# A change to a kernel

A Trainium2 kernel in Tile. Each change is traced through the code before it is run; then its result is given, and at the end why.

## The inputs

From the reference program:

~~~python
D_MODEL = 1024
BATCH = 1
SEQ = 512
DEPTH = 1
NSA_HEADS = 8
NSA_HEAD_DIM = 64
NSA_KV_GROUPS = 2
NSA_WIDTH = NSA_HEADS * NSA_HEAD_DIM
NSA_KV_WIDTH = NSA_KV_GROUPS * NSA_HEAD_DIM
CMP_LEN = 32
CMP_STRIDE = 16
CMP_HIDDEN = 256
SLC_BLOCK = 64
SLC_TOPK = 16
WINDOW = 512
QUERY_BLOCK = 64
BIG = 1e9
SSD_HEADS = 8
SSD_HEAD_DIM = 64
SSD_WIDTH = SSD_HEADS * SSD_HEAD_DIM
SSD_GROUPS = 2
SSD_STATE = 128
SSD_CONV = 4
SSD_CHUNK = 128
DT_MIN = 0.001
DT_MAX = 0.1
MEM_LEN = 256
XA_HEADS = 4
XA_HEAD_DIM = 128
XA_WIDTH = XA_HEADS * XA_HEAD_DIM
MIX_WIDTH = NSA_WIDTH + SSD_WIDTH + XA_WIDTH
ROPE_THETA = 500000.0
ROPE_DIM = NSA_HEAD_DIM // 4
POS_OFFSET_MAX = 1024
EPS = 1e-6
kernel_name = "hymba_nsa_ssd_memory_layer"
_first_inputs = setup_inputs
_narrow_inputs = setup_inputs
~~~

The reference program's inputs, by name, type and shape:

~~~text
x: float32 [1, 512, 1024]
mem: float32 [1, 256, 1024]
positions: int32 [1, 512]
g_in: float32 [1, 1024]
w_in: float32 [1, 1024, 4384]
cmp_pos_k: float32 [1, 32, 64]
w_cmp1_k: float32 [1, 2048, 256]
w_cmp2_k: float32 [1, 256, 64]
cmp_pos_v: float32 [1, 32, 64]
w_cmp1_v: float32 [1, 2048, 256]
w_cmp2_v: float32 [1, 256, 64]
conv_w: float32 [1, 4, 1024]
conv_b: float32 [1, 1024]
dt_bias: float32 [1, 8]
a_log: float32 [1, 8]
d_skip: float32 [1, 8]
g_ssd_norm: float32 [1, 512]
g_mem: float32 [1, 1024]
w_mem_kv: float32 [1, 1024, 1024]
w_out: float32 [1, 1536, 1024]
g_final: float32 [1024]
~~~

## The kernel

This version passes the check below. Parts that the changes do not touch are left out, as marked.

~~~python
import math
from contextlib import ExitStack
import numpy as np
import concourse.bass as bass
import concourse.tile as tile
from concourse import mybir
from concourse._compat import with_exitstack
F32 = mybir.dt.float32
F32R = mybir.dt.float32r
I32 = mybir.dt.int32
AF = mybir.ActivationFunctionType
OP = mybir.AluOpType
AX = mybir.AxisListType
P = 128
S = 512
NT = 4
D = 1024
KT = 8
# ... lines 19 to 21 left out
QA, KC, VC, KS, VS, KW, VW, GL, GA, ZZ, XB, DT, QX, GX = (
    0, 512, 640, 768, 896, 1024, 1152, 1280, 1304, 1816, 2328, 3352, 3360, 3872)
INV = (1.0, 0.1939227432012558, 0.03760603070259094, 0.007292664609849453,
       0.0014142135623842478, 0.00027424818836152554, 5.3182957344688475e-05, 1.0313385246263351e-05)
C_ID, C_CAUS, C_TRI, C_MT, C_CADD, C_CMUL, C_II, C_INV, C_SGN, C_END = (
    0, 128, 256, 384, 512, 640, 768, 830, 831, 832)
# ... lines 28 to 34 stand in the diff
    c[:, C_ID:C_ID + P] = r == k
    c[:, C_CAUS:C_CAUS + P] = np.where(k <= r, 0.0, NEG)
    c[:, C_TRI:C_TRI + P] = r <= k
    c[:, C_MT:C_MT + P] = np.where(k >= r, 0.0, NEG)
# ... lines 39 to 54 left out
def hymba_kernel(ctx: ExitStack, tc: tile.TileContext, A, out, dbg=None):
    nc = tc.nc
    V, SC, G, T, SY = nc.vector, nc.scalar, nc.gpsimd, nc.tensor, nc.sync
    PS = bass.MemoryType.PSUM
    cp = ctx.enter_context(tc.tile_pool(name="consts", bufs=1))
# ... lines 60 to 65 stand in the diff
        if dbg is not None and name in dbg:
            SY.dma_start(dbg[name], ap)
    def split(src, hi, lo, on_act=True, lo_eng=None):
        if on_act:
            SC.activation(hi, src, AF.Copy)
        else:
            V.tensor_copy(hi, src)
        (lo_eng or V).tensor_tensor(lo, src, f(hi), op=OP.subtract)
# ... lines 74 to 80 left out
    cst = cp.tile([P, C_END], F32, name="cst")
# ... lines 82 to 90 left out
    ident = cst[:, C_ID:C_ID + P]
    caus = cst[:, C_CAUS:C_CAUS + P]
    def chunk(src, n):
        st = wp.tile([P, WMAX], F32, name="wst", tag="wst", bufs=2)
        SY.dma_start(st[:, :n], src)
        hi = wp.tile([P, WMAX], F32R, name="whi", tag="whi", bufs=3)
        lo = wp.tile([P, WMAX], F32R, name="wlo", tag="wlo", bufs=3)
# ... lines 98 to 102 left out
    half = cp.tile([P, 1], F32, name="mhalf")
    V.memset(half, -0.5)
    def rstd_of(ss, n, name):
        r = kp.tile([P, 1], F32, name=name, tag="rstd", bufs=6)
        V.tensor_scalar(r, ss, 1.0 / n, EPS, op0=OP.mult, op1=OP.add)
        r2 = kp.tile([P, 1], F32, name=name, tag="rstd", bufs=6)
        G.tensor_tensor(r2, r, half, op=OP.pow)
# ... lines 110 to 121 stand in the diff
        for b in range(2):
            SC.activation(h[:, 4 * b:4 * b + 4], ps[:, 4 * b:4 * b + 4], AF.Copy)
            V.tensor_tensor(l[:, 4 * b:4 * b + 4], ps[:, 4 * b:4 * b + 4], f(h[:, 4 * b:4 * b + 4]), op=OP.subtract)
    xh = cp.tile([P, KT, S], F32R, name="xh")
    xl = cp.tile([P, KT, S], F32R, name="xl")
    for i in range(NT):
        norm_turn(xt[i], gin, xh, xl, i * P)
# ... lines 129 to 137 left out
    V.tensor_scalar(kk, kk, MAGIC, None, op0=OP.subtract)
# ... lines 139 to 141 left out
    for c in (c1, c2, c3):
        V.scalar_tensor_tensor(ang, kk, -c, ang, op0=OP.mult, op1=OP.add)
    lim = 3.1415925
    V.tensor_scalar(ang, ang, lim, -lim, op0=OP.min, op1=OP.max)
    SC.activation(rs, ang, AF.Sin, scale=cst[:, C_SGN:C_SGN + 1])
    SC.activation(rc, ang, AF.Sin, scale=0.5)
    V.tensor_tensor(rc, rc, rc, op=OP.mult)
# ... lines 149 to 168 stand in the diff
        V.tensor_tensor(qr, ps, rc, op=OP.mult)
        G.tensor_tensor(sw, sw, rs, op=OP.mult)
        G.tensor_tensor(qr, qr, sw, op=OP.add)
        return qr
# ... lines 173 to 180 stand in the diff
            for r in range(2):
                SC.activation(a[64 * r:64 * r + 64, g], pv[64 * g:64 * g + 64, :, r], AF.Copy)
        fs = kp.tile([P, 16, 2, 62], F32R, name="fs", tag="m8", bufs=M8)
        for g in range(2):
            av = bass.AP(tensor=a.tensor, offset=a[:, g].offset, ap=[a.ap[0], [1, 16], [8, 31]])
            ft = kp.tile([P, 16, 31], F32, name="ft", tag="t2", bufs=T2)
            G.tensor_tensor(ft, av, prm[:, pcol:pcol + 16].unsqueeze(2).to_broadcast([P, 16, 31]), op=OP.add)
            h, l = fs[:, :, 0, 31 * g:31 * g + 31], fs[:, :, 1, 31 * g:31 * g + 31]
            V.tensor_copy(h, ft)
            V.tensor_tensor(l, ft, f(h), op=OP.subtract)
        return fs
    def compress_mlp(fs, wname):
        ph = pp.tile([P, 256], F32, name="ph", tag="pj", bufs=2)
        n = 0
        for c in range(4):
            hi, lo = chunk(A[wname][c], D)
            hi = hi.rearrange("p (j c) -> p j c", j=4)
            lo = lo.rearrange("p (j c) -> p j c", j=4)
            for jj in range(4):
                st = fs[:, 4 * c + jj].rearrange("p a b -> p (a b)")
# ... lines 201 to 268 stand in the diff
        for i in range(NT):
            ps = pp.tile([P, 280], F32, name="pjv", tag="pj", bufs=2)
            n = 0
            for k in range(KT):
                hi, lo = (w.rearrange("p (k c) -> p k c", c=280)[:, k % 3] for w in vch[k // 3])
# ... lines 274 to 320 stand in the diff
        SC.activation(pc, pc, AF.Exp)
        G.tensor_tensor(pc, pc, cm(C_CMUL), op=OP.mult)
# ... lines 323 to 390 stand in the diff
            hi, lo = chunk(A["wmk"][t], D)
            hi = hi.rearrange("p (k c) -> p k c", k=KT)
            lo = lo.rearrange("p (k c) -> p k c", k=KT)
            ps = pp.tile([P, MEM], F32, name="pjm", tag="pj", bufs=2)
            n = 0
            for k in range(KT):
# ... lines 397 to 402 stand in the diff
        for hf in range(2):
            ch = [chunk(A["wmv"][2 * hf + c], D) for c in range(2)]
            for m in range(2):
                ps = pp.tile([P, 256], F32, name="pjm", tag="pj", bufs=2)
                n = 0
                for k in range(KT):
                    hi, lo = (w.rearrange("p (k c) -> p k c", k=4)[:, k % 4] for w in ch[k // 4])
# ... lines 410 to 432 stand in the diff
        p = kp.tile([P, NT, MEM], F32, name="xp", tag="b4", bufs=B4)
        for i in range(NT):
# ... lines 435 to 452 stand in the diff
        w = [kp.tile([P, NT, 8], F32, name="dw", tag="dw", bufs=6) for _ in range(5)]
        def bc(c):
            return prm[:, c:c + 8].unsqueeze(1).to_broadcast([P, NT, 8])
        V.tensor_tensor(w[0], dtr, bc(P_DTB), op=OP.add)
        V.tensor_scalar(w[1], w[0], -1.0, None, op0=OP.mult)
        V.tensor_tensor(w[1], w[0], w[1], op=OP.min)
        SC.activation(w[1], w[1], AF.Exp)
        V.tensor_scalar(w[2], w[1], 2.0, None, op0=OP.add)
        V.reciprocal(w[2], w[2])
        V.tensor_tensor(w[1], w[1], w[2], op=OP.mult)
        V.tensor_tensor(w[2], w[1], w[1], op=OP.mult)
# ... lines 464 to 466 left out
        V.scalar_tensor_tensor(w[3], w[3], 1.0, w[1], op0=OP.add, op1=OP.mult)
        V.tensor_scalar(w[3], w[3], 2.0, None, op0=OP.mult)
        V.scalar_tensor_tensor(dt, w[0], 0.0, w[3], op0=OP.max, op1=OP.add)
        dump("dt", dt)
        ea = kp.tile([P, 8], F32, name="ea", tag="dw", bufs=6)
        SC.activation(ea, prm[:, P_AL:P_AL + 8], AF.Exp)
        V.scalar_tensor_tensor(w[4], dt, -1.0, ea.unsqueeze(1).to_broadcast([P, NT, 8]), op0=OP.mult, op1=OP.mult)
        ps = pp.tile([P, 32], F32, name="pcs_", tag="pj", bufs=2)
        T.matmul(ps, lhsT=cst[:, C_TRI:C_TRI + P], rhs=w[4].rearrange("p a b -> p (a b)"), start=True, stop=True)
        acs = cp.tile([P, NT, 8], F32, name="acs")
# ... lines 477 to 483 stand in the diff
        eal = cp.tile([P, NT, 8], F32, name="eal")
        SC.activation(eal, acs, AF.Exp)
        lastb = cp.tile([P, NT, 8], F32, name="lastb")
        SY.dma_start(lastb, bass.AP(tensor=arow.tensor, offset=arow.offset + P - 1, ap=[[0, P], [8 * P, NT], [P, 8]]))
        dout = kp.tile([P, NT, 8], F32, name="dout", tag="dw", bufs=6)
        V.tensor_tensor(dout, lastb, acs, op=OP.subtract)
        SC.activation(dout, dout, AF.Exp)
        dtd = cp.tile([P, NT, 8], F32, name="dtd")
        V.tensor_tensor(dtd, dt, dout, op=OP.mult)
        dec = cp.tile([P, NT, 8], F32, name="dec")
# ... lines 494 to 500 stand in the diff
            SD["cw"] = cw
            SD["xs"] = kp.tile([P, NT, S], F32, name="xstok", tag="m8", bufs=M8)
            SD["bc"] = kp.tile([P, 4, S], F32, name="bct", tag="m8", bufs=M8)
            SD["bt"] = kp.tile([P, 2, 3, P], F32, name="btok", tag="b4", bufs=B4)
        cw = SD["cw"]
        acc = kp.tile([P, S], F32, name="cacc", tag="t2", bufs=T2)
        SC.activation(acc, ps, AF.Identity, scale=cw[:, 24 + t:25 + t], bias=cw[:, 32 + t:33 + t])
        for k in range(3):
            sh = 3 - k
            V.scalar_tensor_tensor(acc[:, sh:], ps[:, :S - sh], cw[:, 8 * k + t:8 * k + t + 1], acc[:, sh:],
                                   op0=OP.mult, op1=OP.add)
        th = kp.tile([P, S], F32, name="th2", tag="t2", bufs=T2)
        SC.activation(th, acc, AF.Tanh)
        if t < 4:
            u = kp.tile([P, S], F32, name="xst", tag="t2", bufs=T2)
        else:
            u = SD["bc"][:, t - 4]
            SD["b" if t < 6 else "c", t % 2] = u
        V.scalar_tensor_tensor(u, th, 1.0, acc, op0=OP.add, op1=OP.mult)
        if t < 4:
            pt = pp.tile([P, NT, P], F32, name="pxs", tag="pt", bufs=1)
            for c in range(NT):
                T.transpose(pt[:, c], u[:, c * P:(c + 1) * P], ident)
            SC.activation(SD["xs"][:, :, t * P:(t + 1) * P], pt, AF.Copy)
        elif t < 6:
            pt = pp.tile([P, NT, P], F32, name="pxs", tag="pt", bufs=1)
            for c in range(3):
# ... lines 528 to 534 stand in the diff
        w_ = 264 if hf == 0 else 256
        kc_ = 3 if hf == 0 else 4
        ch = [chunk(A[f"wz{hf}"][c][:, :min(kc_, KT - kc_ * c) * w_], min(kc_, KT - kc_ * c) * w_) for c in range(3 - hf)]
        for i in range(NT):
            ps = pp.tile([P, w_], F32, name="pjz", tag="pj", bufs=2)
            n = 0
            for k in range(KT):
                hi, lo = (w.rearrange("p (k c) -> p k c", c=w_)[:, k % kc_] for w in ch[k // kc_])
# ... lines 543 to 548 stand in the diff
    def hb(col):
# ... lines 550 to 560 stand in the diff
        ar = SD["arow"]
        SY.dma_start(R, bass.AP(tensor=ar.tensor, offset=ar.offset + c * 8 * P, ap=[[0, P], [P, 8], [1, P]]))
        V.tensor_tensor(R, R, SD["acs"][:, c].unsqueeze(2).to_broadcast([P, 8, P]), op=OP.subtract)
        G.tensor_tensor(R, R, cst[:, C_MT:C_MT + P].unsqueeze(1).to_broadcast([P, 8, P]), op=OP.add)
        SC.activation(R, R, AF.Exp)
        pcb = pp.tile([P, 2, P], F32, name="pcb", tag="pt", bufs=1)
        for g in range(2):
            T.matmul(pcb[:, g], lhsT=SD["b", g][:, cs], rhs=SD["c", g][:, cs], start=True, stop=True)
        for g in range(2):
            V.tensor_tensor(R[:, 4 * g:4 * g + 4], R[:, 4 * g:4 * g + 4],
# ... lines 571 to 579 stand in the diff
            for g in range(2):
                T.matmul(py[:, 1, 256 * g:256 * g + 256], lhsT=SD["c", g][:, cs],
                         rhs=SD["prev"][:, 256 * g:256 * g + 256], start=True, stop=True)
# ... lines 583 to 588 stand in the diff
            G.tensor_tensor(h3(xdd), h3(xs), hb(SD["dtd"][:, c]), op=OP.mult)
            pst = pp.tile([P, S], F32, name="pst", tag="pt", bufs=1)
            for g in range(2):
                T.matmul(pst[:, 256 * g:256 * g + 256], lhsT=SD["bt"][:, g, c], rhs=xdd[:, 256 * g:256 * g + 256],
                         start=True, stop=True)
            new = kp.tile([P, S], F32, name="prev", tag="prev", bufs=2)
            if c == 0:
                SC.activation(new, pst, AF.Copy)
            else:
# ... lines 598 to 603 stand in the diff
        SC.activation(sq, y, AF.Square, scale=0.5, accum_out=ss)
# ... lines 605 to 614 stand in the diff
        SY.dma_start(gf, A["g_fin"].partition_broadcast(P))
        for i in range(NT):
            load_x(i)
        p0, p1 = (pp.tile([P, 2, S], F32, name="po2", tag="s", bufs=2) for _ in range(2))
        p2, p3 = (pp.tile([P, S], F32, name="po2", tag="pj", bufs=2) for _ in range(2))
        p4 = pp.tile([P, S], F32, name="po2", tag="pt", bufs=1)
        p5 = pp.tile([P, S], F32, name="po2", tag="po", bufs=1)
        ps = [(p0[:, 0], p0[:, 1]), (p1[:, 0], p1[:, 1]), (p2, p3), (p4, p5)]
# ... lines 623 to 631 stand in the diff
            for m, (x, w) in enumerate(((oh, hi), (oh, lo), (ol, hi))):
                for h in range(2):
                    T.matmul(ps[i][h], lhsT=x[:, q], rhs=w[:, h * S:h * S + S], start=n == 0 and m == 0,
                             stop=n == 11 and m == 2)
        for n, k in enumerate(order[:10]):
# ... lines 637 to 640 left out
        for i in range(NT):
# ... lines 642 to 644 left out
            for h in range(2):
                V.tensor_tensor(x[:, h * S:h * S + S], x[:, h * S:h * S + S], ps[i][h], op=OP.add)
            ss = kp.tile([P, 1], F32, name="ss", tag="ss", bufs=4)
            o = kp.tile([P, D], F32, name="ot", tag="b4", bufs=B4)
            SC.activation(o, x, AF.Square, accum_out=ss)
# ... lines 650 to 674 stand in the diff
DCOLS += [(XB + P * t, P) for t in range(8)] + [(QX + P * t, P) for t in range(4)]
DCOLS += [(GX + P * t, P) for t in range(4)]
def layout(inputs):
    f32 = np.float32
# ... lines 679 to 717 left out
def kernel(**inputs):
# ... lines 719 to 721 left out
    arrays, args = {}, {}
    for name, a in layout(inputs).items():
        arrays[f"in_{name}"] = a
        args[name] = nc.dram_tensor(f"in_{name}", a.shape, mybir.dt.from_np(a.dtype), kind="ExternalInput").ap()
# ... lines 726 to 730 left out
~~~

## The check

Each version is built for the chip and then run in the instruction-level simulator with its race detector on. The run must end, and the outputs must be finite and agree with the reference within bounds. A version can fail by a data race, a semaphore race, a deadlock, NaN or inf, wrong values, a read of memory that it has not written, or a refusal by the build. The simulator fills memory that was never written with NaN and refuses most reads of bytes that still belong to an earlier tile. Tile gives a tile its slot at its first write; tiles of one tag take their slots in the order in which the code first writes them, while other ready work may be reordered; a deadlock over slots is found when the kernel is built. The race detector takes semaphore waits and drains, with what follows from them, as order. Queue order serves between TensorE's matmuls and transposes, except in the row-tile case below; on another engine it does not order a compute instruction's write after an earlier compute instruction's read, whatever the distance. It also counts as data races, when nothing orders them, two engines on one PSUM bank and 32-partition quadrant, reads included; two matmuls from different row tiles of one tiling mode into one bank and quadrant; and two Pool instructions in which different Q7 cores both read or both write the same 16 partitions, the cores being counted from each operand's start partition. A wait on an engine's compute instruction covers its earlier compute instructions. Most reads of SBUF or PSUM bytes last written under another tensor's name are refused, padding included.

## Change 1, to the kernel above

~~~diff
--- before.py
+++ after.py
@@ -28,7 +28,7 @@
 P_CW, P_CB, P_DTB, P_AL, P_DS, P_PK, P_PV, P_W2K, P_W2V, P_GS, P_END = (
     0, 32, 40, 48, 56, 64, 80, 96, 224, 352, 356)
 WMAX = 1024
-B4, T2, M8, QB = 5, 6, 5, 6
+B4, T2, M8, QB = 5, 6, 8, 6
 def shape_constants():
     c = np.zeros((P, C_END), np.float32)
     r, k = np.arange(P)[:, None], np.arange(P)[None, :]
@@ -60,6 +60,7 @@
     wp = ctx.enter_context(tc.tile_pool(name="weights", bufs=4))
     kp = ctx.enter_context(tc.tile_pool(name="work", bufs=2))
     pp = ctx.enter_context(tc.tile_pool(name="psum", bufs=1, space=PS))
+    ctx.enter_context(tc.manual_schedule())
     def f(ap):
         return ap.bitcast(F32)
     def dump(name, ap):
@@ -110,12 +111,11 @@
         return r2
     def norm_turn(src, grow, hi, lo, col):
         ss = kp.tile([P, 1], F32, name="ss", tag="ss", bufs=4)
-        xn = kp.tile([P, D], F32, name="xn", tag="b4", bufs=B4)
-        SC.activation(xn, src, AF.Square, accum_out=ss)
+        ps = pp.tile([P, KT, P], F32, name="pturn", tag="s", bufs=2)
+        SC.activation(ps.rearrange("p k c -> p (k c)"), src, AF.Square, accum_out=ss)
         r = rstd_of(ss, D, "rx")
         xn2 = kp.tile([P, D], F32, name="xn", tag="b4", bufs=B4)
         V.scalar_tensor_tensor(xn2, src, r, grow, op0=OP.mult, op1=OP.mult)
-        ps = pp.tile([P, KT, P], F32, name="pturn", tag="s", bufs=2)
         for k in range(KT):
             T.transpose(ps[:, k], xn2[:, k * P:(k + 1) * P], ident)
         h, l = hi[:, :, col:col + P], lo[:, :, col:col + P]
@@ -149,20 +149,18 @@
     V.tensor_scalar(rc, rc, -2.0, 1.0, op0=OP.mult, op1=OP.add)
     dump("rc", rc)
     dump("rs", rs)
-    def passes(hi_a, lo_a, hi_b, lo_b):
-        return ((hi_a, hi_b), (hi_a, lo_b), (lo_a, hi_b))
-    def proj_d(idx, ps=None):
+    done = set()
+    def proj_d(idx):
         hi, lo = chunk(A["wd"][idx], D)
         hi = hi.rearrange("p (k c) -> p k c", k=KT)
         lo = lo.rearrange("p (k c) -> p k c", k=KT)
         ps = pp.tile([P, S], F32, name="pj", tag="pj", bufs=2)
-        n = 0
         for k in range(KT):
-            for w, x in ((hi, xh), (lo, xh), (hi, xl)):
-                T.matmul(ps, lhsT=w[:, k], rhs=x[:, k], start=n == 0, stop=n == 3 * KT - 1)
-                n += 1
+            for m, (w, x) in enumerate(((hi, xh), (lo, xh), (hi, xl))):
+                T.matmul(ps, lhsT=w[:, k], rhs=x[:, k], start=k == 0 and m == 0, stop=k == KT - 1 and m == 2)
+            yield 0.65
         return ps
-    def rotate(ps, shape, cc, ss_, name):
+    def rotate(ps):
         sw = kp.tile([P, S], F32, name="sw", tag="t2", bufs=T2)
         qr = kp.tile([P, S], F32, name="qr", tag="t2", bufs=T2)
         V.stream_shuffle(sw, ps, SWAP)
@@ -173,8 +171,8 @@
     dtiles = {}
     for n_, (c0, w) in enumerate(DCOLS):
         dtiles[c0] = n_
-    def compress_in(c0, pcol, name):
-        ps = proj_d(dtiles[c0])
+    def compress_in(c0, pcol):
+        ps = yield from proj_d(dtiles[c0])
         a = kp.tile([P, 2, 256], F32, name="cin", tag="t2", bufs=T2)
         pv = ps.rearrange("p (u r) -> p u r", r=2)
         for g in range(2):
@@ -201,68 +199,74 @@
                 for w in (hi, lo):
                     T.matmul(ph[:124], lhsT=st, rhs=w[:, jj], start=n == 0, stop=n == 31)
                     n += 1
-        hs = kp.tile([P, 256], F32, name="hs", tag="t1", bufs=4)
+            yield 0.87
+        hs = kp.tile([P, 256], F32, name="hs", tag="t1", bufs=3)
         SC.activation(hs[:124], ph[:124], AF.Copy)
         pt = pp.tile([P, 2, 62], F32, name="pht", tag="pj", bufs=2)
         for m in range(2):
             T.matmul(pt[:, m], lhsT=hs[:124, m * P:(m + 1) * P], rhs=cst[:124, C_II:C_II + 62], start=True, stop=True)
-        th = kp.tile([P, 2, 62], F32, name="th", tag="t1", bufs=4)
+        th = kp.tile([P, 2, 62], F32, name="th", tag="t1", bufs=3)
         SC.activation(th, pt, AF.Tanh, scale=0.5)
-        ht = kp.tile([P, 2, 62], F32, name="ht", tag="t1", bufs=4)
+        ht = kp.tile([P, 2, 62], F32, name="ht", tag="t1", bufs=3)
         V.scalar_tensor_tensor(ht, th, 1.0, pt, op0=OP.add, op1=OP.mult)
         return ht
     AT = {}
-    def keys():
+    def keys_c():
         kcs = cp.tile([P, 2, 2, 32], F32R, name="kcs")
         V.memset(f(kcs), 0.0)
-        vcs = cp.tile([64, 2, P], F32R, name="vcs")
-        V.memset(f(vcs), 0.0)
-        fsk = compress_in(KC, P_PK, "k")
-        ht = compress_mlp(fsk, "w1k")
+        fsk = yield from compress_in(KC, P_PK)
+        yield from z_half(1)
+        ht = yield from compress_mlp(fsk, "w1k")
         pk = pp.tile([P, 62], F32, name="pk", tag="pj", bufs=2)
         for m in range(2):
             T.matmul(pk[:64], lhsT=prm[:, P_W2K + 64 * m:P_W2K + 64 * m + 64], rhs=ht[:, m], start=m == 0, stop=m == 1)
-        kc = kp.tile([64, 2, 31], F32, name="kc", tag="t1", bufs=4)
+        kc = kp.tile([64, 2, 31], F32, name="kc", tag="t1", bufs=3)
         SC.activation(kc.rearrange("p a b -> p (a b)"), pk[:64], AF.Copy, scale=0.5)
-        ksw = kp.tile([64, 2, 31], F32, name="ksw", tag="t1", bufs=4)
+        ksw = kp.tile([64, 2, 31], F32, name="ksw", tag="t1", bufs=3)
         V.stream_shuffle(ksw, kc, SWAP)
         cb_ = rc[0:64, 31::16].unsqueeze(1).to_broadcast([64, 2, 31])
         sb_ = rs[0:64, 31::16].unsqueeze(1).to_broadcast([64, 2, 31])
         V.tensor_tensor(kc, kc, cb_, op=OP.mult)
         V.tensor_tensor(ksw, ksw, sb_, op=OP.mult)
         V.tensor_tensor(kc, kc, ksw, op=OP.add)
-        dump("kc", kc)
         V.tensor_copy(kcs[0:64, :, 0, 0:31], kc)
         V.tensor_tensor(kcs[0:64, :, 1, 0:31], kc, f(kcs[0:64, :, 0, 0:31]), op=OP.subtract)
         V.tensor_copy(kcs[64:128, :, 1, 0:31], f(kcs[0:64, :, 0, 0:31]))
         V.tensor_copy(kcs[64:128, :, 0, 0:31], f(kcs[0:64, :, 1, 0:31]))
-        fsv = compress_in(VC, P_PV, "v")
-        ht = compress_mlp(fsv, "w1v")
+        AT["kcs"] = kcs
+    def values_c():
+        vcs = cp.tile([64, 2, P], F32R, name="vcs")
+        V.memset(f(vcs), 0.0)
+        fsv = yield from compress_in(VC, P_PV)
+        yield from q_tile(0)
+        ht = yield from compress_mlp(fsv, "w1v")
         for g in range(2):
             pv = pp.tile([P, 64], F32, name="pv", tag="pj", bufs=2)
             for m in range(2):
                 T.matmul(pv[:31], lhsT=ht[:, m, 31 * g:31 * g + 31], rhs=prm[:, P_W2V + 64 * m:P_W2V + 64 * m + 64],
                          start=m == 0, stop=m == 1)
-            vc = kp.tile([32, 64], F32, name="vc", tag="t1", bufs=4)
+            vc = kp.tile([32, 64], F32, name="vc", tag="t1", bufs=3)
             SC.activation(vc[:31], pv[:31], AF.Copy, scale=0.5)
             V.tensor_copy(vcs[0:31, g, 0:64], vc[:31])
             V.tensor_tensor(vcs[0:31, g, 64:128], vc[:31], f(vcs[0:31, g, 0:64]), op=OP.subtract)
             V.tensor_copy(vcs[32:64, g], f(vcs[0:32, g]))
-        dump("vcs", f(vcs))
-        kst = [kp.tile([P, 2, NT, 2, P], F32R, name=f"kst{g}", tag="m8", bufs=M8) for g in range(2)]
-        ksA = [k[:, 0] for k in kst]
-        ksB = [k[:, 1] for k in kst]
-        for b, c0 in ((0, KS), (1, KW)):
-            kr = rotate(proj_d(dtiles[c0]), None, None, None, "k")
-            dump(f"kr{b}", kr)
-            krv = kr.rearrange("p (j c) -> p j c", j=NT)
-            for g in range(2):
-                r, o = 64 * g, 64 - 64 * g
-                X, Y = (ksA[g], ksB[g]) if g == 0 else (ksB[g], ksA[g])
-                SC.activation(X[r:r + 64, :, b], krv[r:r + 64], AF.Copy)
-                V.tensor_tensor(Y[r:r + 64, :, b], krv[r:r + 64], f(X[r:r + 64, :, b]), op=OP.subtract)
-                SC.activation(Y[o:o + 64, :, b], f(X[r:r + 64, :, b]), AF.Copy)
-                V.tensor_copy(X[o:o + 64, :, b], f(Y[r:r + 64, :, b]))
+        AT["vcs"] = vcs
+    def keys(b, c0):
+        if b == 0:
+            kst = [kp.tile([P, 2, NT, 2, P], F32R, name=f"kst{g}", tag="m8", bufs=M8) for g in range(2)]
+            AT["ksA"] = [k[:, 0] for k in kst]
+            AT["ksB"] = [k[:, 1] for k in kst]
+        ksA, ksB = AT["ksA"], AT["ksB"]
+        kr = rotate((yield from proj_d(dtiles[c0])))
+        krv = kr.rearrange("p (j c) -> p j c", j=NT)
+        for g in range(2):
+            r, o = 64 * g, 64 - 64 * g
+            X, Y = (ksA[g], ksB[g]) if g == 0 else (ksB[g], ksA[g])
+            SC.activation(X[r:r + 64, :, b], krv[r:r + 64], AF.Copy)
+            V.tensor_tensor(Y[r:r + 64, :, b], krv[r:r + 64], f(X[r:r + 64, :, b]), op=OP.subtract)
+            SC.activation(Y[o:o + 64, :, b], f(X[r:r + 64, :, b]), AF.Copy)
+            V.tensor_copy(X[o:o + 64, :, b], f(Y[r:r + 64, :, b]))
+    def values():
         vst = kp.tile([P, NT, 2, 2, P], F32R, name="vst", tag="m8", bufs=M8)
         gate = cp.tile([P, NT, 24], F32, name="gate")
         vch = [chunk(A["wv"][c][:, :840 if c < 2 else 560], 840 if c < 2 else 560) for c in range(3)]
@@ -274,47 +278,49 @@
                 for x, w in ((xh, hi), (xh, lo), (xl, hi)):
                     T.matmul(ps, lhsT=x[:, k, i * P:(i + 1) * P], rhs=w, start=n == 0, stop=n == 23)
                     n += 1
+                yield 0.36
             src = ps[:, 0:256].rearrange("p (a c) -> p a c", a=4)
             vv = vst[:, i].rearrange("p b g c -> p (b g) c")
             SC.activation(vv[:, :, 0:64], src, AF.Copy)
             V.tensor_tensor(vv[:, :, 64:128], src, f(vv[:, :, 0:64]), op=OP.subtract)
             SC.activation(gate[:, i], ps[:, 256:280], AF.Tanh, scale=0.5)
         V.tensor_scalar(gate, gate, 1.0, 0.5, op0=OP.add, op1=OP.mult)
-        dump("gate", gate)
-        AT.update(kcs=kcs, vcs=vcs, ksA=ksA, ksB=ksB, vst=vst, gate=gate)
+        AT.update(vst=vst, gate=gate)
     def silu2(ps, dst, w=S):
         th = kp.tile([P, S], F32, name="th2", tag="t2", bufs=T2)
         SC.activation(th[:, :w], ps, AF.Tanh, scale=0.5)
         V.scalar_tensor_tensor(dst, th[:, :w], 1.0, ps, op0=OP.add, op1=OP.mult)
     qst, gat = {}, {}
     def q_tile(t):
-        qr = rotate(proj_d(dtiles[QA + P * t]), None, None, None, "q")
+        qr = rotate((yield from proj_d(dtiles[QA + P * t])))
         for e in range(2):
             q = kp.tile([P, S], F32R, name="qst", tag="qst", bufs=QB)
             qst[2 * t + e] = q
             r, o = 64 * e, 64 - 64 * e
             SC.activation(q[r:r + 64], qr[r:r + 64], AF.Copy, scale=0.125)
             V.scalar_tensor_tensor(q[o:o + 64], qr[r:r + 64], 0.125, f(q[r:r + 64]), op0=OP.mult, op1=OP.subtract)
+        done.add(("q", t))
     def ga_tile(t):
-        ps = proj_d(dtiles[GA + P * t])
+        ps = yield from proj_d(dtiles[GA + P * t])
         gat[t] = kp.tile([P, S], F32, name="gat", tag="qst", bufs=QB)
         silu2(ps, gat[t])
-    OT = {}
-    oall = cp.tile([P, 12, S], F32, name="oall")
-    def unit(g, i):
-        n = i + 1
-        kcs, vcs, ksA, ksB, vst, gate = (AT[k] for k in ("kcs", "vcs", "ksA", "ksB", "vst", "gate"))
-        qs = slice(i * P, n * P)
-        sc = pp.tile([P, 4, 32], F32, name="sc", tag="pt", bufs=1)
-        for e in range(4):
-            for ab in range(2):
-                T.matmul(sc[:, e], lhsT=qst[4 * g + e][:, qs], rhs=kcs[:, g, ab], start=ab == 0, stop=ab == 1)
-        pc = kp.tile([P, 4, 32], F32, name="pc", tag="pc", bufs=1)
-        st = kp.tile([P, 4, 4], F32, name="st", tag="st", bufs=2)
+        done.add(("ga", t))
+    O = {}
+    def cmp_soft(t):
+        g = t // 2
+        kcs, gate = AT["kcs"], AT["gate"]
+        sc = pp.tile([P, NT, 2, 32], F32, name="sc", tag="pt", bufs=1)
+        for i in range(NT):
+            for e in range(2):
+                for ab in range(2):
+                    T.matmul(sc[:, i, e], lhsT=qst[2 * t + e][:, i * P:(i + 1) * P], rhs=kcs[:, g, ab],
+                             start=ab == 0, stop=ab == 1)
+        pc = kp.tile([P, NT, 2, 32], F32, name="pc", tag="pc", bufs=1)
+        st = kp.tile([P, 4, NT, 2], F32, name="st", tag="st", bufs=2)
         def b4(col):
-            return col.unsqueeze(2).to_broadcast([P, 4, 32])
+            return col.unsqueeze(3).to_broadcast([P, NT, 2, 32])
         def cm(c):
-            return cst[:, c + 32 * i:c + 32 * i + 32].unsqueeze(1).to_broadcast([P, 4, 32])
+            return cst[:, c:c + P].rearrange("p (i n) -> p i n", i=NT).unsqueeze(2).to_broadcast([P, NT, 2, 32])
         V.tensor_tensor(pc, sc, cm(C_CADD), op=OP.add)
         V.tensor_reduce(st[:, 0], pc, axis=AX.X, op=OP.max)
         V.tensor_tensor(pc, pc, b4(st[:, 0]), op=OP.subtract)
@@ -323,68 +329,107 @@
         V.tensor_reduce(st[:, 1], pc, axis=AX.X, op=OP.add)
         V.tensor_scalar(st[:, 1], st[:, 1], 1e-30, None, op0=OP.max)
         V.reciprocal(st[:, 2], st[:, 1])
-        V.tensor_tensor(st[:, 3], st[:, 2], gate[:, i, 12 * g:12 * g + 12:3], op=OP.mult)
+        V.tensor_tensor(st[:, 3], st[:, 2], gate[:, :, 6 * t:6 * t + 6:3], op=OP.mult)
         G.tensor_tensor(pc, pc, b4(st[:, 3]), op=OP.mult)
-        ptc = pp.tile([P, 4, P], F32, name="ptc", tag="pt", bufs=1)
-        for e in range(4):
-            T.transpose(ptc[0:32, e], pc[:, e], ident)
-        pcs = kp.tile([64, 4, P], F32R, name="pcs", tag="pcs", bufs=1)
+        return pc
+    def cmp_turn(pc):
+        ptc = pp.tile([P, NT, 2, P], F32, name="ptc", tag="s", bufs=2)
+        for i in range(NT):
+            for e in range(2):
+                T.transpose(ptc[0:32, i, e], pc[:, i, e], ident)
+        pcs = kp.tile([64, NT, 2, P], F32R, name="pcs", tag="pcs", bufs=1)
         SC.activation(pcs[0:32], ptc[0:32], AF.Copy)
         V.tensor_tensor(pcs[32:64], ptc[0:32], f(pcs[0:32]), op=OP.subtract)
-        po = pp.tile([P, 4, P], F32, name="po", tag="po", bufs=1)
-        T.matmul(po, lhsT=vcs[:, g], rhs=pcs, start=True, stop=False)
-        ex = []
-        for e in range(4):
-            h = 4 * g + e
-            s = pp.tile([P, NT, 2, P], F32, name="sc2", tag="s", bufs=2)
-            for j0 in range(0, n, 2):
-                j1 = min(n, j0 + 2)
-                for m, kk_ in enumerate((ksA[g], ksB[g])):
-                    T.matmul(s[:, j0:j1], lhsT=qst[h][:, qs], rhs=kk_[:, j0:j1], start=m == 0, stop=m == 1)
-            V.tensor_tensor(s[:, i], s[:, i], caus.unsqueeze(1).to_broadcast([P, 2, P]), op=OP.add)
-            nm = kp.tile([P, 2], F32, name="nm", tag="nm", bufs=8)
-            V.tensor_reduce(nm, s[:, :n].rearrange("p j b k -> p b j k"), axis=AX.XY, op=OP.max, negate=True)
-            p = kp.tile([P, NT, 2, P], F32, name="pr", tag="b4", bufs=B4)
-            rsum = kp.tile([P, 2], F32, name="rsum", tag="nm", bufs=8)
+        return pcs
+    def soft(t, i, e):
+        g, h, n = t // 2, 2 * t + e, i + 1
+        gate = AT["gate"]
+        s = pp.tile([P, NT, 2, P], F32, name="sc2", tag="s", bufs=2)
+        for j0 in range(0, n, 2):
+            j1 = min(n, j0 + 2)
+            for m, kk_ in enumerate((AT["ksA"][g], AT["ksB"][g])):
+                T.matmul(s[:, j0:j1], lhsT=qst[h][:, i * P:(i + 1) * P], rhs=kk_[:, j0:j1], start=m == 0, stop=m == 1)
+        V.tensor_tensor(s[:, i], s[:, i], caus.unsqueeze(1).to_broadcast([P, 2, P]), op=OP.add)
+        nm = kp.tile([P, 2], F32, name="nm", tag="nm", bufs=8)
+        V.tensor_reduce(nm, s[:, :n].rearrange("p j b k -> p b j k"), axis=AX.XY, op=OP.max, negate=True)
+        p = kp.tile([P, NT, 2, P], F32, name="pr", tag="b4", bufs=B4)
+        rsum = kp.tile([P, 2], F32, name="rsum", tag="nm", bufs=8)
+        for b in range(2):
+            SC.activation(p[:, :n, b], s[:, :n, b], AF.Exp, bias=nm[:, b:b + 1], accum_out=rsum[:, b:b + 1])
+        rr = kp.tile([P, 2], F32, name="rr", tag="nm", bufs=8)
+        V.tensor_scalar(rsum, rsum, 1e-30, None, op0=OP.max)
+        V.reciprocal(rr, rsum)
+        for b in range(2):
+            c = 3 * h + 1 + b
+            G.tensor_scalar(p[:, :n, b], p[:, :n, b], rr[:, b:b + 1], gate[:, i, c:c + 1], op0=OP.mult, op1=OP.mult)
+        return p
+    def apply(t, i, ps2, pcs):
+        g, n = t // 2, i + 1
+        vst, vcs = AT["vst"], AT["vcs"]
+        if i % 2 == 0:
+            O["po"] = pp.tile([P, 2, 2, P], F32, name="po", tag="po", bufs=1)
+        po = O["po"][:, i % 2]
+        T.matmul(po, lhsT=vcs[:, g], rhs=pcs[:, i], start=True, stop=False)
+        for j in range(n):
+            pt = pp.tile([P, 2, 2, P], F32, name="pt", tag="pt", bufs=1)
             for b in range(2):
-                SC.activation(p[:, :n, b], s[:, :n, b], AF.Exp, bias=nm[:, b:b + 1], accum_out=rsum[:, b:b + 1])
-            rr = kp.tile([P, 2], F32, name="rr", tag="nm", bufs=8)
-            V.tensor_scalar(rsum, rsum, 1e-30, None, op0=OP.max)
-            V.reciprocal(rr, rsum)
+                for e in range(2):
+                    T.transpose(pt[:, b, e], ps2[e][:, j, b], ident)
+            pth = kp.tile([P, 2, 2, P], F32R, name="pth", tag="pth", bufs=2)
+            ptl = kp.tile([P, 2, 2, P], F32R, name="ptl", tag="ptl", bufs=2)
+            split(pt, pth, ptl)
+            yield 0.44
             for b in range(2):
-                c = 3 * h + 1 + b
-                G.tensor_scalar(p[:, :n, b], p[:, :n, b], rr[:, b:b + 1], gate[:, i, c:c + 1], op0=OP.mult, op1=OP.mult)
-            ex.append(p)
-        for j in range(n):
-            for b in range(2):
-                pt = pp.tile([P, 4, P], F32, name="pt", tag="pt", bufs=1)
-                for e in range(4):
-                    T.transpose(pt[:, e], ex[e][:, j, b], ident)
-                pth = kp.tile([P, 4, P], F32R, name="pth", tag="pth", bufs=3)
-                ptl = kp.tile([P, 4, P], F32R, name="ptl", tag="ptl", bufs=3)
-                split(pt, pth, ptl)
                 for w in (pth, ptl):
-                    T.matmul(po, lhsT=vst[:, j, b, g], rhs=w, start=False,
-                             stop=(j == n - 1 and b == 1 and w is ptl))
-        o2 = kp.tile([P, 2, 2, P], F32, name="o2", tag="t2", bufs=T2)
-        pov = po.rearrange("p (t e) q -> p e t q", e=2)
-        SC.activation(o2[0:64, 0], pov[64:128, 0], AF.Copy)
-        SC.activation(o2[64:128, 0], pov[64:128, 1], AF.Copy)
-        SC.activation(o2[64:128, 1], pov[0:64, 1], AF.Copy)
-        V.tensor_tensor(o2[0:64, 0], o2[0:64, 0], pov[0:64, 0], op=OP.add)
-        V.tensor_tensor(o2[64:128, 0], o2[64:128, 0], o2[64:128, 1], op=OP.add)
-        for t in range(2):
-            tt = 2 * g + t
-            V.scalar_tensor_tensor(oall[:, tt, qs], o2[:, 0, t], 0.5, gat[tt][:, qs], op0=OP.mult, op1=OP.mult)
+                    T.matmul(po, lhsT=vst[:, j, b, g], rhs=w[:, b], start=False, stop=(j == n - 1 and b == 1 and w is ptl))
+            yield 0.44
+        if i % 2:
+            pov = O["po"]
+            o2 = kp.tile([P, 2, 2, P], F32, name="o2", tag="t2", bufs=T2)
+            SC.activation(o2[0:64, 0], pov[64:128, :, 0], AF.Copy)
+            SC.activation(o2[64:128, 0], pov[64:128, :, 1], AF.Copy)
+            SC.activation(o2[64:128, 1], pov[0:64, :, 1], AF.Copy)
+            V.tensor_tensor(o2[0:64, 0], o2[0:64, 0], pov[0:64, :, 0], op=OP.add)
+            V.tensor_tensor(o2[64:128, 0], o2[64:128, 0], o2[64:128, 1], op=OP.add)
+            c = slice((i - 1) * P, (i + 1) * P)
+            V.scalar_tensor_tensor(O["a"][:, t, c].rearrange("p (a b) -> p a b", a=2), o2[:, 0], 0.5,
+                                   gat[t][:, c].rearrange("p (a b) -> p a b", a=2), op0=OP.mult, op1=OP.mult)
+    def attention():
+        O["a"] = kp.tile([P, 4, S], F32, name="oa", tag="m8", bufs=M8)
+        prev = iter(())
+        for t in range(4):
+            yield ("q", t)
+            pc = cmp_soft(t)
+            yield 0.8
+            for _ in range(3):
+                c = next(prev, None)
+                if c:
+                    yield c
+            pcs = cmp_turn(pc)
+            yield 0.5
+            for i in range(NT):
+                ps2 = []
+                for e in range(2):
+                    ps2.append(soft(t, i, e))
+                    yield 0.22 * (i + 1)
+                    for _ in range(2 if e == 0 and i else 1):
+                        c = next(prev, None)
+                        if c:
+                            yield c
+                yield from prev
+                yield ("ga", t)
+                prev = apply(t, i, ps2, pcs)
+        yield from prev
     def mem_kv():
         gm = kp.tile([P, D], F32, name="grow", tag="b4", bufs=B4)
-        SY.dma_start(gm, A["g_mem"].partition_broadcast(P))
+        nc.scalar.dma_start(gm, A["g_mem"].partition_broadcast(P))
         mt = kp.tile([P, 2, D], F32, name="mt", tag="m8", bufs=M8)
         mh = kp.tile([P, KT, MEM], F32R, name="mh", tag="m8", bufs=M8)
         ml = kp.tile([P, KT, MEM], F32R, name="ml", tag="m8", bufs=M8)
         for m in range(2):
-            SY.dma_start(mt[:, m], A["mem"][m * P:(m + 1) * P])
+            nc.scalar.dma_start(mt[:, m], A["mem"][m * P:(m + 1) * P])
             norm_turn(mt[:, m], gm, mh, ml, m * P)
+            yield 0.9
         km = kp.tile([P, 2, 4, MEM], F32R, name="km", tag="m8", bufs=M8)
         kmh, kml = km[:, 0], km[:, 1]
         for t in range(4):
@@ -397,6 +442,7 @@
                 for w, x in ((hi, mh), (lo, mh), (hi, ml)):
                     T.matmul(ps, lhsT=w[:, k], rhs=x[:, k], start=n == 0, stop=n == 23)
                     n += 1
+                yield 0.33
             split(ps, kmh[:, t], kml[:, t])
         vm = kp.tile([P, 2, 2, S], F32R, name="vm", tag="m8", bufs=M8)
         vmh, vml = vm[:, 0], vm[:, 1]
@@ -410,23 +456,25 @@
                     for x, w in ((mh, hi), (mh, lo), (ml, hi)):
                         T.matmul(ps, lhsT=x[:, k, m * P:(m + 1) * P], rhs=w, start=n == 0, stop=n == 23)
                         n += 1
+                    yield 0.33
                 split(ps, vmh[:, m, hf * 256:hf * 256 + 256], vml[:, m, hf * 256:hf * 256 + 256])
-        return kmh, kml, vmh, vml
-    def xa_head(h, kv):
-        kmh, kml, vmh, vml = kv
+        AT["mem"] = (kmh, kml, vmh, vml)
+    def xa_scores(h):
+        kmh, kml, vmh, vml = AT["mem"]
         scale = 128.0 ** -0.5
-        ps = proj_d(dtiles[QX + P * h])
-        qh = kp.tile([P, S], F32R, name="xqh", tag="pth", bufs=3)
-        ql = kp.tile([P, S], F32R, name="xql", tag="ptl", bufs=3)
+        ps = yield from proj_d(dtiles[QX + P * h])
+        qh = kp.tile([P, S], F32R, name="xqh", tag="pth", bufs=2)
+        ql = kp.tile([P, S], F32R, name="xql", tag="ptl", bufs=2)
         split(ps, qh, ql)
-        ps = proj_d(dtiles[GX + P * h])
-        gx = kp.tile([P, S], F32, name="gxt", tag="t2", bufs=T2)
+        ps = yield from proj_d(dtiles[GX + P * h])
+        gx = kp.tile([P, S], F32, name="gxt", tag="gx", bufs=1)
         silu2(ps, gx)
         s = pp.tile([P, NT, MEM], F32, name="xs", tag="s", bufs=2)
         for i in range(NT):
             qs = slice(i * P, (i + 1) * P)
             for m, (a, b) in enumerate(((qh, kmh), (qh, kml), (ql, kmh))):
                 T.matmul(s[:, i], lhsT=a[:, qs], rhs=b[:, h], start=m == 0, stop=m == 2)
+            yield 0.33
         nm = kp.tile([P, 3, NT], F32, name="xnm", tag="xnm", bufs=2)
         V.tensor_reduce(nm[:, 0], s, axis=AX.X, op=OP.max)
         V.tensor_scalar(nm[:, 0], nm[:, 0], -scale, None, op0=OP.mult)
@@ -435,18 +483,25 @@
             SC.activation(p[:, i], s[:, i], AF.Exp, bias=nm[:, 0, i:i + 1], scale=scale, accum_out=nm[:, 1, i:i + 1])
         V.reciprocal(nm[:, 2], nm[:, 1])
         G.tensor_tensor(p, p, nm[:, 2].unsqueeze(2).to_broadcast([P, NT, MEM]), op=OP.mult)
-        po = pp.tile([P, S], F32, name="xo", tag="po", bufs=1)
+        return p, gx
+    def xa_apply(h, p, gx):
+        kmh, kml, vmh, vml = AT["mem"]
+        if h == 0:
+            O["x"] = kp.tile([P, 4, S], F32, name="ox", tag="m8", bufs=M8)
+        po = pp.tile([P, S], F32, name="xo", tag="pj", bufs=2)
         for m in range(2):
             pt = pp.tile([P, NT, P], F32, name="xpt", tag="pt", bufs=1)
             for i in range(NT):
                 T.transpose(pt[:, i], p[:, i, m * P:(m + 1) * P], ident)
-            pth = kp.tile([P, NT, P], F32R, name="pth", tag="pth", bufs=3)
-            ptl = kp.tile([P, NT, P], F32R, name="ptl", tag="ptl", bufs=3)
+            yield 0.44
+            pth = kp.tile([P, NT, P], F32R, name="pth", tag="pth", bufs=2)
+            ptl = kp.tile([P, NT, P], F32R, name="ptl", tag="ptl", bufs=2)
             split(pt, pth, ptl)
             vs = slice(h * P, (h + 1) * P)
             for q, (a, b) in enumerate(((vmh, pth), (vml, pth), (vmh, ptl))):
                 T.matmul(po, lhsT=a[:, m, vs], rhs=b, start=m == 0 and q == 0, stop=m == 1 and q == 2)
-        V.scalar_tensor_tensor(oall[:, 8 + h], po, 0.5, gx, op0=OP.mult, op1=OP.mult)
+            yield 0.65
+        V.scalar_tensor_tensor(O["x"][:, h], po, 0.5, gx, op0=OP.mult, op1=OP.mult)
     SD = {}
     def ssd_dt():
         dt = cp.tile([P, NT, 8], F32, name="dt")
@@ -477,7 +532,7 @@
         V.tensor_copy(acs.rearrange("p a b -> p (a b)"), ps)
         pt = pp.tile([P, P], F32, name="pact", tag="pj", bufs=2)
         T.transpose(pt[:32], acs.rearrange("p a b -> p (a b)"), ident)
-        at = kp.tile([32, P], F32, name="at", tag="t1", bufs=4)
+        at = kp.tile([32, P], F32, name="at", tag="t1", bufs=3)
         SC.activation(at, pt[:32], AF.Copy)
         arow = nc.dram_tensor("a_rows", (32, P), F32).ap()
         SY.dma_start(arow, at)
@@ -494,7 +549,7 @@
         SC.activation(dec, lastb, AF.Exp)
         SD.update(dt=dt, acs=acs, arow=arow, eal=eal, dtd=dtd, dec=dec)
     def ssd_xbc(t):
-        ps = proj_d(dtiles[XB + P * t])
+        ps = yield from proj_d(dtiles[XB + P * t])
         if t == 0:
             cw = cp.tile([P, 40], F32, name="cwh")
             V.tensor_scalar(cw, prm[:, P_CW:P_CW + 40], 0.5, None, op0=OP.mult)
@@ -528,7 +583,7 @@
                 T.transpose(pt[:, c], u[:, c * P:(c + 1) * P], ident)
             SC.activation(SD["bt"][:, t - 4], pt[:, 0:3], AF.Copy)
     dtr = cp.tile([P, NT, 8], F32, name="dtr")
-    def ssd_z(hf):
+    def z_half(hf):
         if hf == 0:
             SD["z2"] = kp.tile([P, NT, S], F32, name="z2", tag="m8", bufs=M8)
         z2 = SD["z2"]
@@ -543,6 +598,7 @@
                 for x, w in ((xh, hi), (xh, lo), (xl, hi)):
                     T.matmul(ps, lhsT=x[:, k, i * P:(i + 1) * P], rhs=w, start=n == 0, stop=n == 23)
                     n += 1
+                yield 0.33
             silu2(ps[:, :256], z2[:, i, hf * 256:hf * 256 + 256], 256)
             if hf == 0:
                 V.tensor_copy(dtr[:, i], ps[:, 256:264])
@@ -550,11 +606,12 @@
         return col.unsqueeze(2).to_broadcast([P, 8, 64])
     def h3(ap):
         return ap.rearrange("p (h d) -> p h d", h=8)
-    def ssd_chunk(c):
+    def ssd_decay(c):
         if c == 0:
             gs = cp.tile([P, 4], F32, name="gssd")
             V.tensor_scalar(gs, prm[:, P_GS:P_GS + 4], 0.5, None, op0=OP.mult)
             SD["g"] = gs
+            O["b"] = kp.tile([P, 4, S], F32, name="ob", tag="m8", bufs=M8)
         cs = slice(c * P, (c + 1) * P)
         xs = SD["xs"][:, c]
         R = kp.tile([P, 8, P], F32, name="R", tag="b4", bufs=B4)
@@ -571,9 +628,15 @@
                             pcb[:, g].unsqueeze(1).to_broadcast([P, 4, P]), op=OP.mult)
         xdt = kp.tile([P, S], F32, name="xdt", tag="t2", bufs=T2)
         G.tensor_tensor(h3(xdt), h3(xs), hb(SD["dt"][:, c]), op=OP.mult)
+        SD["R", c], SD["xdt", c] = R, xdt
+        yield 0.44
+    def ssd_mix(c):
+        cs = slice(c * P, (c + 1) * P)
+        xs, R, xdt = SD["xs"][:, c], SD["R", c], SD["xdt", c]
         py = pp.tile([P, 2, S], F32, name="py", tag="s", bufs=2)
         for h in range(8):
             T.matmul(py[:, 0, 64 * h:64 * h + 64], lhsT=R[:, h], rhs=xdt[:, 64 * h:64 * h + 64], start=True, stop=True)
+        yield 1.75
         y = kp.tile([P, S], F32, name="y", tag="t2", bufs=T2)
         G.tensor_tensor(h3(y), h3(xs), hb(prm[:, P_DS:P_DS + 8]), op=OP.mult)
         if c:
@@ -583,6 +646,7 @@
             yo = kp.tile([P, S], F32, name="yo", tag="t2", bufs=T2)
             V.tensor_tensor(h3(yo), h3(py[:, 1]), hb(SD["eal"][:, c]), op=OP.mult)
             G.tensor_tensor(y, y, yo, op=OP.add)
+            yield 0.9
         V.tensor_tensor(y, y, py[:, 0], op=OP.add)
         if c < 3:
             xdd = kp.tile([P, S], F32, name="xdd", tag="t2", bufs=T2)
@@ -598,6 +662,7 @@
                 G.tensor_tensor(h3(new), h3(SD["prev"]), hb(SD["dec"][:, c]), op=OP.mult)
                 V.tensor_tensor(new, new, pst, op=OP.add)
             SD["prev"] = new
+            yield 0.9
         G.tensor_tensor(y, y, SD["z2"][:, c], op=OP.mult)
         ss = kp.tile([P, 1], F32, name="ss", tag="ss", bufs=4)
         sq = kp.tile([P, S], F32, name="sq", tag="t2", bufs=T2)
@@ -605,10 +670,14 @@
         r = rstd_of(ss, S, "ry")
         yn = kp.tile([P, S], F32, name="yn", tag="t2", bufs=T2)
         V.tensor_scalar(yn, y, r, None, op0=OP.mult)
+        SD["yn", c] = yn
+    def ssd_out(c):
+        cs = slice(c * P, (c + 1) * P)
         pt = pp.tile([P, 4, P], F32, name="pyt", tag="pt", bufs=1)
         for t in range(4):
-            T.transpose(pt[:, t], yn[:, t * P:(t + 1) * P], ident)
-        V.tensor_tensor(oall[:, 4:8, cs], pt, SD["g"].unsqueeze(2).to_broadcast([P, 4, P]), op=OP.mult)
+            T.transpose(pt[:, t], SD["yn", c][:, t * P:(t + 1) * P], ident)
+        V.tensor_tensor(O["b"][:, :, cs], pt, SD["g"].unsqueeze(2).to_broadcast([P, 4, P]), op=OP.mult)
+        yield 0.44
     def out_proj():
         xt.clear()
         gf = kp.tile([P, D], F32, name="grow", tag="b4", bufs=B4)
@@ -623,9 +692,9 @@
         order = [4, 5, 6, 7, 8, 9, 10, 11, 0, 1, 2, 3]
         def part(k):
             hi, lo = chunk(A["wo"][k], D)
-            oh = kp.tile([P, S], F32R, name="oh", tag="pth", bufs=3)
-            ol = kp.tile([P, S], F32R, name="ol", tag="ptl", bufs=3)
-            split(oall[:, k], oh, ol, on_act=False)
+            oh = kp.tile([P, S], F32R, name="oh", tag="pth", bufs=2)
+            ol = kp.tile([P, S], F32R, name="ol", tag="ptl", bufs=2)
+            split(O["abx"[k // 4]][:, k % 4], oh, ol, on_act=False)
             return hi, lo, oh, ol
         def mm(i, n, hi, lo, oh, ol):
             q = slice(i * P, (i + 1) * P)
@@ -650,25 +719,60 @@
             r = rstd_of(ss, D, "rf")
             V.scalar_tensor_tensor(x, x, r, gf, op0=OP.mult, op1=OP.mult)
             SY.dma_start(out[i * P:(i + 1) * P], x)
-    kv = mem_kv()
-    ssd_z(0)
-    ssd_dt()
-    for t in range(8):
-        ssd_xbc(t)
-    ssd_z(1)
-    for c in range(NT):
-        ssd_chunk(c)
-    keys()
-    for g in range(2):
-        for t in range(2):
-            q_tile(2 * g + t)
-        for t in range(2):
-            ga_tile(2 * g + t)
-        for i in range(NT):
-            unit(g, i)
-    for h in range(4):
-        xa_head(h, kv)
-    dump("oall", oall)
+    def weave(a, b, ca, cb):
+        pa = pb = 0.0
+        a_on = b_on = True
+        while a_on or b_on:
+            if a_on and (not b_on or pa * cb <= pb * ca):
+                c = next(a, None)
+                if c is None:
+                    a_on = False
+                elif isinstance(c, tuple):
+                    while c not in done:
+                        d = next(b)
+                        pb += 0.0 if isinstance(d, tuple) else d
+                else:
+                    pa += c
+            else:
+                c = next(b, None)
+                if c is None:
+                    b_on = False
+                else:
+                    pb += c
+        return pa, pb
+    def chain(*gens):
+        for g in gens:
+            yield from g
+    def call(fn, *args):
+        fn(*args)
+        yield 0.1
+    for _ in chain(z_half(0), call(ssd_dt), *(ssd_xbc(t) for t in range(4))):
+        pass
+    for _ in chain(mem_kv(), *(ssd_xbc(t) for t in range(4, 8))):
+        pass
+    def ssd():
+        yield from ssd_decay(0)
+        for c in range(NT):
+            if c < 3:
+                yield from ssd_decay(c + 1)
+            yield from ssd_mix(c)
+            if c:
+                yield from ssd_out(c - 1)
+        yield from ssd_out(3)
+    W0 = weave(ssd(), chain(keys_c(), values_c(), keys(0, KS), keys(1, KW), values()), 18.0, 58.0)
+    def xa():
+        for t in range(4):
+            if t:
+                yield from q_tile(t)
+            yield from ga_tile(t)
+            if t == 0:
+                st = yield from xa_scores(0)
+            else:
+                yield from xa_apply(t - 1, *st)
+                st = yield from xa_scores(t)
+        yield from xa_apply(3, *st)
+    W1 = weave(attention(), xa(), 62.0, 92.0)
+    print("weave", W0, W1)
     out_proj()
 DCOLS = [(c, P) for c in (KC, VC, KS, KW)]
 DCOLS += [(QA + P * t, P) for t in range(4)] + [(GA + P * t, P) for t in range(4)]
~~~

### Trace

1. Hunks in order.
- `M8` 5 to 8: three more slots of tag `m8`.
- `tc.manual_schedule()` is entered.
- `norm_turn`: the Square output moves from a `b4` tile to PSUM `pturn` (tag `s`).
- `proj_d`, `compress_in`, `compress_mlp` become generators; `t1` bufs 4 to 3.
- `keys` splits into `keys_c`, `values_c`, `keys`, `values`; `z_half(1)` and `q_tile(0)` are nested inside them.
- `oall` is removed; `O["a"]`, `O["b"]`, `O["x"]` take `m8` slots.
- `unit` splits into `cmp_soft`, `cmp_turn`, `soft`, `apply`; `ptc` moves to tag `s` with 2 banks; `po` is [P,2,2,P]; `pth`/`ptl` bufs 3 to 2.
- `mem_kv` DMAs move to the ScalarE queue.
- `xa_head` splits; `gx` gets tag `gx` with bufs 1; `xo` moves from `po` to `pj`.
- `ssd_chunk` splits into decay, mix and out.
- `weave` interleaves the writing order.

2. SBUF growth per partition. An `m8` slot is 8 KiB: +24. `oall` was 12×512×4 = 24 KiB: −24. `pth`, `ptl`: −4. `t1`: −1. `gx`: +2. `pc` grows from 512 B to 1 KiB: +0.5. `pcs` grows from 2 to 4 KiB: +2. The net is about −0.5 KiB. PSUM is `pj` 2 + `s` 2×2 + `pt` 1 + `po` 1 = 8 banks; `ptc` at 4 KiB fits an `s` slot. Space closes.

3. `norm_turn`. ScalarE writes fp32 [P,1024] into PSUM, a 4-byte dtype. The transposes need `xn2`, which needs `r`, which needs `ss` from that same activation, so they follow it. The Trainium skill, "PSUM — Partial Sum Buffer", states that ScalarE writes leave the written-bits alone; the same page has a transpose issued with the first flag overwrite. The flag that `T.transpose` sets is not printed.

4. Tag `m8` before the weave: `z2`, `fs` not yet, `xs`, `bc` (3); `mt`, `mh`, `ml`, `km` (7); `vm` (8). `mt` dies after `norm_turn`, `mh`/`ml` after `vm`. Live at W0: `z2`, `xs`, `bc`, `km`, `vm` = 5. `fsk` dies before `fsv`, which dies before `kst`. Then `O["b"]` (first written in `ssd_out(0)`), `kst0`, `kst1` make 8. `vst` is the ninth and needs `xs`, `bc` or `z2` released, which happens after `ssd_mix(3)`. Does `ssd` finish before `values`? Step 5 counts.

5. W0 totals. `ssd`: decay 4×0.44 = 1.76, mix 7 + 2.7 + 2.7 = 12.4, out 1.76: 15.92. Side b: `keys_c` 5.2 + 10.56 + 3.48 = 19.24; `values_c` 5.2 + 5.2 + 3.48 = 13.88, reaching 33.12; `keys` 10.4, reaching 43.52; `values` 11.52, reaching 55.04. Side a runs while pb ≥ 3.22·pa. `vst` is first written at the end of `i=0`, pb = 46.4, so pa ≤ 14.4 admits a. Side a: decay0 .44, decay1 .88, mix0 2.63, 3.53; decay2 3.97; mix1 5.72, 6.62, 7.52; out0 7.96; decay3 8.4; mix2 10.15, 11.05, 11.95; out1 12.39; mix3 14.14, then 15.04. At pa = 14.14 a needs pb ≥ 45.56, reached within `values` i=0, and it writes the last reads of `bc`. So `bc` is free before `vst` is written. The `m8` count closes narrowly. In W1, `km`, `vm`, `ob`, `kst`×2, `vst`, `oa`, `ox` make 8, which fits.

6. `z2[:, c]` is read whole at the end of `ssd_mix(0)`, run when pa = 3.53, needing pb ≥ 11.4. `z_half(1)` finishes token tile 0 at pb = 5.2 + 2.64 = 7.84, and all tiles by 15.76. Mix1 reads tile 1 at pa = 7.52, pb ≥ 24.2. Written before read.

7. Tag `t2`, 6 slots, in W0. At pa = 3.53: `xdt1` live; the tail writes `sq`, `yn0`, then `xdt2`. Mix1: live `xdt1` until its matmuls, `yn0`, `xdt2`, `y`, then `yo` (dies at once), `xdd`, `sq`, `yn1`. Side a holds across a yield `yn0`, `xdt2`, `y`: 3, with a peak of `y`, `sq` or `yn1` at 5. Side b holds no `t2` tile across a yield and needs `a` + `ft` or `sw` + `qr`: 2 more. With free-pool allocation this stays within 6.

8. Tag `b4`, 5 slots. In W0: `bt`, `R0`, `R1`, then `R2` after `R0` dies: at most 4. In W1: the previous `ps2` pair stays live while `prev` is drained, the new pair makes 4, and `xp` from `xa_scores` makes 5. `yield from prev` ends the old pair before the next `soft`. Exactly 5.

9. Tags `pth`/`ptl`, 2 slots. `apply` holds one across `yield 0.44`. `xa_scores` holds `xqh` across a `proj_d`; `xa_apply` holds none across a yield. Side a's next `pth` follows the reads of its previous one. Peak 2.

10. Tag `pt`, 1 slot. In `xa_apply`, `xpt` is written by transposes, then `yield 0.44`, then `split(pt, pth, ptl)`. During that yield `weave` may run side a, which writes a `pt` tile in `apply` or `cmp_soft`. That write needs `xpt` released, so it needs the later-written `split`, whose `pth` write comes after side a's `pth` write in tag order. Side a's `pth` needs side a's `pt`, which needs the release. The chain is: a.pt waits b.split; b.pth is first written after a.pth; a.pth waits a.pt. This is a cycle, if side a writes `pt` and `pth` in that gap.

11. Does it? After the yield pb rises by 0.44, worth 0.30 of pa, so side a takes about one step when the two are balanced. There are 8 such gaps. Side a steps in `apply` alternate between transposes plus split and matmuls; with `soft` steps mixed in, about a third of the steps write `pt`. Totals: b is 10.4×4 − 5.2 + 11.72×4 + 2.18×4 = 92.0; a is 4×(1.3 + 4.4 + 8.8) = 58. Side b before `xa_apply(0)`: 5.2 + 11.72 + 10.4 = 27.32, then 27.76 at the first gap, threshold pa ≤ 18.71. Side a for t=0: waits on `("ga",0)` at pa 1.74; steps .8, 1.3, 1.52, 1.74; i=1: 2.18, 2.62, 3.06, 3.5; i=2: 4.16, 4.6, 5.04, 5.7, 6.14, 6.58; i=3: 7.46, 7.9, 8.34, 9.22, 9.66, 10.1, 10.54, 10.98. At `("q",1)` b is pulled to `done.add`, returning inside `ga_tile(1)` at pb 22.77. t=1: 11.78, 12.22, 12.66, 13.1, 13.6, 13.82, 14.26, 14.48, 14.92, 15.36, 15.8, 16.24; here `("ga",1)` is needed, with a resuming at pb ≥ 24.1. The pull runs b until `done` holds it: `next(b)` passes `done.add` and continues into `xa_apply(0)`, writes `xpt` and returns 0.44. So b stops in the gap at pb 27.76.

12. Side a at pa 16.24 runs up to 18.71: `soft(1,1,0)` gives 16.68, then `next(prev)` enters `apply(1,0)`, which writes `pt` by transposes and `pth` by `split`, with `xpt` unread. The cycle of step 10 is formed on the page.

13. Remaining places. The `start=True` into `po` for odd `i` clears the bits of the bank after the even group has ended, leaving data. `gate[:, :, 6t:6t+6:3]` picks 3h for both heads. `s[:, i]` groups in `xa_scores` run in sequence. These close.

14. Weighing. Space, first writes and indices close. The single `pt` slot held across the yield in `xa_apply(0)`, with `apply(1,0)` written into that gap and `pth` ordered by tag, gives a cycle over slots. The build is expected to report a deadlock.

Verdict before the run: it deadlocks (chance of passing: 6 in 100).

### Result

The version deadlocked.

~~~text
DeadlockException: Deadlock detected!
Tile wst_2797 (needed by I-2798, InstDMACopy from kernel.py::96) is waiting for a slot of tag 'wst' (without tag= or offset=, a tile's tag is its name) of pool 'weights' (bufs=2); all of that tag's slots are held by wst_2609, wst_2713.
Tile pt_2513 (needed by I-2514, InstMatmult from kernel.py::377) is waiting for a slot of tag 'pt' (without tag= or offset=, a tile's tag is its name) of pool 'psum' (bufs=1); all of that tag's slots are held by xpt_2491.
If the tiles on a line above must be live at the same time, raise bufs= for their tag or give some of them another tag.
  line 831, in kernel: with tile.TileContext(nc) as tc:
~~~

## Trying a fix

Steps 10 to 12 found this cycle: `xpt_2491`, from `xa_apply`, holds the one `pt` slot for which `pt_2513` (I-2514) waits. `wst_2797` (I-2798) is queued behind it, with `wst_2609` and `wst_2713` unreleased. The `split` must be written before the yield.

~~~diff
--- before.py
+++ after.py
@@ -494,8 +494,8 @@
             for i in range(NT):
                 T.transpose(pt[:, i], p[:, i, m * P:(m + 1) * P], ident)
-            yield 0.44
             pth = kp.tile([P, NT, P], F32R, name="pth", tag="pth", bufs=2)
             ptl = kp.tile([P, NT, P], F32R, name="ptl", tag="ptl", bufs=2)
             split(pt, pth, ptl)
+            yield 0.44
             vs = slice(h * P, (h + 1) * P)
             for q, (a, b) in enumerate(((vmh, pth), (vml, pth), (vmh, ptl))):
~~~

No `pt` tile then crosses a yield unread, so either side can write the next. `xa_apply` now holds one `pth` and one `ptl` across the gap, and `apply` at most one more of each, which fills the two slots. `xqh` is dead by then. `b4` at five and `m8` at eight remain full but close in the written order. A later fault that the deadlock hid, in values or races, is the main risk; a pass is likely. Chance of passing: 82 in 100.

The patched version passed the check.

The run confirms that with `split` written before `yield 0.44` the build ends and values and races pass; the patched version was not run on a chip. The patch cures the fault and keeps the yield, now between `split` and the matmuls. It gives up only side a's work written between the transposes and `split`. That `wst_2797` merely queued behind the cycle is borne out. The printed code shows no other unread `pt` tile across a yield.

## Why change 1 failed

The check's rule decides the case: a slot is taken at first write, and tiles of one tag are first written in the order of the code; here the slot of `xpt` frees only after its last read, in `split`. In the passing kernel `xa_head` had no yields, so no other stream could write a `pt` or `pth` tile between the transposes and their `split`.

On a chip. The build stops while the instructions are being ordered, so no program exists and nothing reaches a chip.

The trace in hindsight. Steps 10 to 12 decided it and hold: step 11's doubt whether side a lands in the gap is settled by the message, and the patched version passed with only that gap moved.

False steps:
- Step 4 counts `bc` ahead of `mt`, `mh`, `ml`, `km` and `vm`. `bc` is first written in `ssd_xbc(4)`, after `mem_kv`, so `m8` never holds 8 tiles before the weave. The 5 live at W0 stand.

In step 11, 44 of side a's 120 costed yields follow a `pt` write (40 in `apply`, 4 in `cmp_soft`), about a third, and the values 58, 22.77 and 27.76 recount.

Step 3 rested on an unprinted flag.

To carry over. When generators are interleaved to reorder a Tile kernel, check every yield for a tile whose last read is written only after it. If the tag's slots can all be held in that way and the other stream writes that tag in the gap, ask whether the late read in turn waits for the other stream. Here it did, through the first-write order of tag `pth`, and that closed the cycle. A tag with `bufs=1` is the case in which one held tile is enough.
